# A change to a kernel

A Trainium2 kernel in Tile. Each change is traced through the code before it is run; then its result is given, and at the end why.

## The inputs

From the reference program:

~~~python
D_MODEL = 2048
BATCH = 1
SEQ = 256
DEPTH = 1
CHUNK = 64
LEFT_CHUNKS = 8
BAND = LEFT_CHUNKS + 1
N_HEADS = 16
HEAD_DIM = 64
ATTN_WIDTH = N_HEADS * HEAD_DIM
MAX_REL = 128
POOL_WINDOWS = (2, 4, 8, 16)
N_POOL_GROUPS = len(POOL_WINDOWS)
POOL_WIDTH = D_MODEL // 2
POOL_GROUP = POOL_WIDTH // N_POOL_GROUPS
IN_WIDTH = 3 * ATTN_WIDTH + POOL_WIDTH + 2 * D_MODEL
D_FF = ((8 * D_MODEL + 3 * 256 - 1) // (3 * 256)) * 256
EPS = 1e-6
NEG_INF = -1e30
D_MIX = D_MODEL
NSA_HEADS = 8
NSA_KV_HEADS = 2
NSA_GROUP = NSA_HEADS // NSA_KV_HEADS
NSA_HEAD_DIM = 128
NSA_WIDTH = NSA_HEADS * NSA_HEAD_DIM
NSA_KV_WIDTH = NSA_KV_HEADS * NSA_HEAD_DIM
CMP_BLOCK = 32
CMP_STRIDE = 16
SLC_BLOCK = 64
SLC_TOP_N = 16
WINDOW = 512
SLC_QBLK = 64
WIN_QBLK = 128
RWKV_WIDTH = D_MIX - NSA_WIDTH
RWKV_HEAD_DIM = 64
RWKV_HEADS = RWKV_WIDTH // RWKV_HEAD_DIM
DECAY_LORA = 64
AAA_LORA = 64
SHIFT_COLS = 3 * RWKV_WIDTH + DECAY_LORA + AAA_LORA
NUM_BUCKETS = 32
MAX_DISTANCE = 1024
def setup_inputs(seed=0):
    out = dict(first_inputs(seed))
    for name, value in second_inputs(seed + 1).items():
        if name != "x":
            out[name + "_2"] = value
    return out
def setup_inputs(seed=0):
    import zlib
    import numpy as np
    out = dict(_drawn_inputs(seed))
    spreads = {}
    factors = {'norm_mix': 3.164,
     'rel_bias': 4.624,
     'pool_scale': 3.52,
     'cmp_pos_k_2': 27.11,
     'cmp_pos_v_2': 3.566,
     'rwkv_ln_b_2': 3.88,
     'norm_ffn': 8.0}
    for name, (base, spread) in spreads.items():
        noise = np.random.default_rng([zlib.crc32(name.encode()), seed]).standard_normal(out[name].shape)
        drawn = base * np.exp(spread * noise) if base else spread * noise
        out[name] = __import__('jax').numpy.asarray(drawn.astype(out[name].dtype))
    for name, factor in factors.items():
        out[name] = (out[name] * factor).astype(out[name].dtype)
    return out
~~~

## The kernel

This version passes the check below. Parts that the changes do not touch are left out, as marked.

~~~python
import math
from collections import deque
from contextlib import ExitStack
import concourse.bass as bass
import concourse.tile as tile
from concourse import mybir
from concourse._compat import with_exitstack
F32 = mybir.dt.float32
F32R = mybir.dt.float32r
I32 = mybir.dt.int32
AF = mybir.ActivationFunctionType
OP = mybir.AluOpType
AX = mybir.AxisListType
PSUM = bass.MemoryType.PSUM
DRAM = bass.MemoryType.DRAM
P = 128
S = 256
D = 2048
KD = D // P
D_FF = 5632
KF = D_FF // P
EPS = 1e-6
GN_EPS = 64e-5
NEG = -1e30
BUCKET_LO = [0, 1, 2, 3, 4, 5, 6, 7, 8, 9, 10, 11, 12, 13, 14, 15, 16, 21, 27, 35, 46, 59, 77, 99, 128, 166, 216, 256]
CMP_N = 15
@with_exitstack
def block_kernel(ctx: ExitStack, tc: tile.TileContext, I: dict, out: bass.AP):
    nc = tc.nc
    consts = ctx.enter_context(tc.tile_pool(name="consts", bufs=1))
    wpool = ctx.enter_context(tc.tile_pool(name="w", bufs=3))
    psum = ctx.enter_context(tc.tile_pool(name="psum", bufs=2, space=PSUM))
    dpool = ctx.enter_context(tc.tile_pool(name="dram", bufs=1, space=DRAM))
    cur = {}
    def slot(*shape, dt=F32):
        n = 1
        for s in shape[1:]:
            n *= s
        t = cur["slots"].tile([P, 512], dt, name="sl")
        v = t[:shape[0], :n]
        if len(shape) == 3:
            v = v.rearrange("p (a b) -> p a b", a=shape[1])
        elif len(shape) == 4:
            v = v.rearrange("p (a b c) -> p a b c", a=shape[1], b=shape[2])
        return v
    def small(n, name="sm", bufs=8):
        return consts.tile([P, n], F32, name=name, bufs=bufs)
    def pside():
        return psum.tile([P, 512], F32, name="ps", bufs=4)
    def bc(ap2, n):
        return ap2[:, None, :].to_broadcast([ap2.shape[0], n, ap2.shape[1]])
    def rev(ap):
        dims = [list(d) for d in ap.ap]
        st, n = dims[-1]
        dims[-1] = [-st, n]
        return bass.AP(tensor=ap.tensor, offset=ap.offset + st * (n - 1), ap=dims)
    def pad3(ap2, n):
        return ap2[:, :, None].to_broadcast([ap2.shape[0], ap2.shape[1], n])
    jp = consts.tile([P, 129], I32)
    nc.gpsimd.iota(jp, pattern=[[1, 129]], base=0, channel_multiplier=-1)
    ident = consts.tile([P, P], F32)
    nc.vector.tensor_scalar(ident, jp[:, :P], 0.0, None, op0=OP.is_equal)
    ones = consts.tile([P, P], F32)
    nc.vector.memset(ones, 1.0)
    epsc = consts.tile([P, 2], F32)
    nc.vector.memset(epsc[:, 0:1], EPS)
    nc.vector.memset(epsc[:, 1:2], GN_EPS)
    PF = 3
    class Block:
        pass
    blocks = []
    def add_block(src, nk, nc_, mm, conv=True, pre=None, need=(), side=0.0, after=None):
        b = Block()
        b.src, b.nk, b.nc, b.mm, b.conv, b.pre, b.need, b.side, b.after = src, nk, nc_, mm, conv, pre, need, side, after
        blocks.append(b)
    def load(b):
        n = b.nk * b.nc
        t = wpool.tile([P, 1024], F32, name="raw", bufs=4)
        b.raw = t[:, :n].rearrange("p (k n) -> p k n", k=b.nk)
        nc.sync.dma_start(b.raw, b.src)
    def conv(b):
        if not b.conv:
            return
        n = b.nk * b.nc
        h = wpool.tile([P, 1024], F32R, name="hi", bufs=3)
        l = wpool.tile([P, 1024], F32R, name="lo", bufs=3)
        b.hi = h[:, :n].rearrange("p (k n) -> p k n", k=b.nk)
        b.lo = l[:, :n].rearrange("p (k n) -> p k n", k=b.nk)
        nc.scalar.copy(b.hi, b.raw)
        nc.vector.tensor_sub(b.lo, b.raw, b.hi)
    sides = deque()
    debt = [0.0]
    def advance(ns):
        debt[0] += ns
        while debt[0] > 0 and sides:
            g = sides[0]
            try:
                debt[0] -= next(g)
            except StopIteration:
                sides.remove(g)
        if not sides:
            debt[0] = 0.0
    def finish(g):
        for _ in g:
            pass
        if g in sides:
            sides.remove(g)
    def run_blocks():
        n = len(blocks)
        for i in range(min(PF, n)):
            load(blocks[i])
        conv(blocks[0])
        for i, b in enumerate(blocks):
            if i + 1 < n:
                conv(blocks[i + 1])
            if i + PF < n:
                load(blocks[i + PF])
            for g in b.need:
                finish(g())
            if b.pre:
                b.pre()
            b.mm(b)
            if b.after:
                b.after()
            if b.side:
                advance(b.side)
    def wview(w, r0, nk, c0, ncols):
        return w[r0:r0 + nk * P, c0:c0 + ncols].rearrange("(k p) n -> p k n", p=P)
    def gemm_ws(w, KT, c0, ncols, xop, evac, kb=4, side=0.0, need=()):
        st = {}
        npair = (ncols + P - 1) // P
        def mk(k0, nk):
            def mm(b):
                if k0 == 0:
                    st["ps"] = psum.tile([P, 2, 512], F32, name="acc")
                ps = st["ps"]
                for c in range(npair):
                    m = min(P, ncols - c * P)
                    for k in range(nk):
                        kk = k0 + k
                        cs = slice(c * P, c * P + m)
                        x = xop(kk)
                        nc.tensor.matmul(ps[:m, c], b.hi[:, k, cs], x, start=(kk == 0), stop=False,
                                         skip_group_check=True)
                        nc.tensor.matmul(ps[:m, c, :S], b.lo[:, k, cs], x[:, :S], start=False, stop=(kk == KT - 1),
                                         skip_group_check=True)
                if k0 + nk == KT:
                    evac(ps)
            return mm
        for k0 in range(0, KT, kb):
            nk = min(kb, KT - k0)
            add_block(wview(w, k0 * P, nk, c0, ncols), nk, ncols, mk(k0, nk), side=side, need=need if k0 == 0 else ())
    def gemm_xs(w, KT, c0, ncols, xop, evac, kb, side=0.0, need=(), pre=None):
        st = {}
        def mk(k0, nk):
            def mm(b):
                if k0 == 0:
                    st["ps"] = psum.tile([P, 2, 512], F32, name="acc")
                ps = st["ps"]
                for t in range(2):
                    o = ps[:, t, :ncols]
                    for k in range(nk):
                        kk = k0 + k
                        x = xop(kk)
                        xh = x[:, t * P:(t + 1) * P]
                        xl = x[:, S + t * P:S + (t + 1) * P]
                        nc.tensor.matmul(o, xh, b.hi[:, k], start=(kk == 0), stop=False, skip_group_check=True)
                        nc.tensor.matmul(o, xh, b.lo[:, k], start=False, stop=False, skip_group_check=True)
                        nc.tensor.matmul(o, xl, b.hi[:, k], start=False, stop=(kk == KT - 1), skip_group_check=True)
                if k0 + nk == KT:
                    evac(ps)
            return mm
        for k0 in range(0, KT, kb):
            nk = min(kb, KT - k0)
            add_block(wview(w, k0 * P, nk, c0, ncols), nk, ncols, mk(k0, nk), side=side, need=need if k0 == 0 else (),
                      pre=pre if k0 == 0 else None)
    def ev_add(ps, m=P, n=2):
        t = slot(m, n, S)
        nc.scalar.copy(t, ps[:m, :n, S:])
        nc.vector.tensor_add(t, ps[:m, :n, :S], t)
        return t
    def split(dst, src, scale=None):
        if scale is None:
            nc.scalar.copy(dst[..., :S], src)
            nc.vector.tensor_sub(dst[..., S:], src, dst[..., :S])
        else:
            nc.scalar.activation(dst[..., :S], src, AF.Copy, scale=scale)
            nc.vector.scalar_tensor_tensor(dst[..., S:], src, scale, dst[..., :S], op0=OP.mult, op1=OP.subtract)
    def rsqrt(dst, src, n_eps=0):
        nc.scalar.activation(dst, src, AF.Sqrt, bias=epsc[:dst.shape[0], n_eps:n_eps + 1])
        nc.vector.reciprocal(dst, dst)
    xpool = ctx.enter_context(tc.tile_pool(name="xp", bufs=1))
    xres = xpool.tile([P, KD, S], F32, name="xres")
    def new_xop():
        return xpool.tile([P, KD, 512], F32R, name="xop")
    p1 = ExitStack()
    un = p1.enter_context(tc.tile_pool(name="un1", bufs=5))
    cur["slots"] = p1.enter_context(tc.tile_pool(name="sl1", bufs=12))
    def unit(dt=F32, *shape):
        t = un.tile([P, 4096], dt, name="unit")
        if len(shape) == 2:
            return t.rearrange("p (a b) -> p a b", a=shape[0])
        return t
# ... lines 204 to 210 left out
    vt = consts.tile([P, 120], F32)
    mu = consts.tile([P, 25], F32)
# ... lines 213 to 229 left out
    def vec(nme, k):
        return vt[:, vo[nme] + k:vo[nme] + k + 1]
# ... lines 232 to 234 left out
        ps = pside()
# ... lines 236 to 248 left out
    R1 = consts.tile([P, S], F32, name="R", bufs=2)
    ps = pside()
    for t in range(2):
        nc.tensor.transpose(ps[:, t * P:(t + 1) * P], rst[:, t:t + 1].to_broadcast([P, P]), ident)
    nc.vector.tensor_copy(R1, ps[:, :S])
    R1b = bc(R1, 2)
    tz1 = dpool.tile([16, 384], F32, name="tz1")
    tz2 = dpool.tile([8, 384], F32, name="tz2")
# ... lines 257 to 262 left out
    ps = pside()
# ... lines 264 to 267 left out
    ps = pside()
    nc.tensor.matmul(ps[:16, 0:128], rbT[:, 16:32], anti, start=True, stop=True)
    nc.tensor.matmul(ps[:16, 128:256], rbT[:, 0:16], anti, start=False, stop=True, skip_group_check=True)
    e1 = slot(P, 384)
    nc.vector.tensor_copy(e1[:16, 0:128], rb[:16, 256:257].to_broadcast([16, 128]))
    nc.vector.tensor_copy(e1[:16, 128:384], ps[:16, :256])
    nc.gpsimd.dma_start(tz1, e1[:16])
    tb = slot(P, 8)
    nc.gpsimd.dma_start(tb[:32], I["rel_bias_table_2"])
    ps = pside()
# ... lines 278 to 282 left out
    for b in range(27):
        lo, hi = BUCKET_LO[b], BUCKET_LO[b + 1]
        m0, m1 = 255 - (hi - 1), 255 - lo + 1
        nc.vector.tensor_copy(e2[:8, m0:m1], tbT[:8, b:b + 1].to_broadcast([8, m1 - m0]))
    nc.gpsimd.dma_start(tz2, e2[:8])
    def toeplitz(tz, h0, n):
        return bass.AP(tensor=tz.tensor, offset=tz.offset + h0 * 384, ap=[[1, P], [384, n], [1, S]])
# ... lines 290 to 294 left out
    def x1op(k):
        return xop1[:, k]
    def ev_u(j):
        def f(ps):
            s = ev_add(ps)
            nc.vector.tensor_mul(uT[:, 2 * j:2 * j + 2], s, R1b)
        return f
    def ev_q(j):
        def f(ps):
            s = ev_add(ps)
            for t in range(2):
                ts = slice(t * P, (t + 1) * P)
                nc.vector.scalar_tensor_tensor(rev(qT[:, 2 * j:2 * j + 2, ts]), s[:, :, ts], 0.125, R1b[:, :, ts],
                                               op0=OP.mult, op1=OP.mult)
        return f
    def ev_k(j):
        def f(ps):
            s = ev_add(ps)
            nc.vector.tensor_mul(kT[:, 2 * j:2 * j + 2], s, R1b)
        return f
    def ev_v(c):
        def f(ps):
            for t in range(2):
                nc.scalar.activation(vn[:, t, c * 512:(c + 1) * 512], ps[:, t], AF.Copy, scale=rst[:, t:t + 1])
        return f
# ... lines 320 to 328 left out
    def pool_diff():
        io = slot(P, S)
        nc.gpsimd.iota(io, pattern=[[1, S]], base=1, channel_multiplier=0, allow_small_or_imprecise_dtypes=True)
        for g in range(4):
            w = 2 << g
            cnt = slot(P, S)
            nc.vector.tensor_scalar(cnt, io, float(w), None, op0=OP.min)
            nc.vector.reciprocal(cnt, cnt)
            u = uT[:, 2 * g:2 * g + 2]
            s = u
            st = 1
            while st < w:
                t = slot(P, 2, S)
                nc.vector.tensor_copy(t[:, :, :st], s[:, :, :st])
                nc.vector.tensor_add(t[:, :, st:], s[:, :, st:], s[:, :, :S - st])
                s = t
                st *= 2
                yield 150.0
            d = slot(P, 2, S)
            nc.vector.tensor_mul(d, s, bc(cnt, 2))
            d2 = slot(P, 2, S)
            nc.vector.tensor_sub(d2, d, u)
            split(dop[:, 2 * g:2 * g + 2], d2)
            yield 150.0
    pool_gen = pool_diff()
    def start_pool():
        sides.append(pool_gen)
    blocks[4 * 4 - 1].after = start_pool
    yb = unit(F32R, 8, 512)
    pw = I["pool_w"][0].rearrange("g c e -> (g c) e")
    def pool_mm(gg):
        def mm(b):
            for g in range(2):
                gi = 2 * gg + g
                ps = psum.tile([P, 2, 512], F32, name="acc")
                for c in range(2):
                    cs = slice(c * P, (c + 1) * P)
                    for k in range(2):
                        x = dop[:, 2 * gi + k]
                        nc.tensor.matmul(ps[:, c], b.hi[:, 2 * g + k, cs], x, start=(k == 0), stop=False,
                                         skip_group_check=True)
                        nc.tensor.matmul(ps[:, c, :S], b.lo[:, 2 * g + k, cs], x[:, :S], start=False, stop=(k == 1),
                                         skip_group_check=True)
                s = ev_add(ps)
                for c in range(2):
                    split(yb[:, 2 * gi + c], s[:, c], vec("pool_scale", 2 * gi + c))
        return mm
    for gg in range(2):
        add_block(wview(pw, gg * 512, 4, 0, 256), 4, 256, pool_mm(gg), need=(lambda: pool_gen,) if gg == 0 else ())
    def attention():
        W = {}
        def scores(hp):
# ... lines 381 to 385 left out
            for h in range(2):
                hs = slice(64 * h, 64 * h + 64)
                pz = pside()
                nc.tensor.matmul(pz[:, :S], qT[hs, hp, P:], kT[hs, hp], start=True, stop=True)
                nc.tensor.matmul(pz[:, S:S + P], qT[hs, hp, :P], kT[hs, hp, :P], start=False, stop=True,
                                 skip_group_check=True)
                nc.vector.tensor_add(s1[:, h], pz[:, :S], bt[:, h])
# ... lines 393 to 418 left out
        def pv_(hp):
            ta, tb_ = W.pop(hp)
            po = pside()
            for h in range(2):
                hs = slice(64 * h, 64 * h + 64)
                cs = slice((2 * hp + h) * 64, (2 * hp + h) * 64 + 64)
                nc.tensor.matmul(po[hs, :S], vn[:, 0, cs], ta[:, h], start=True, stop=False, skip_group_check=True)
                nc.tensor.matmul(po[hs, P:S], vn[:, 1, cs], tb_[:, h], start=False, stop=True, skip_group_check=True)
            o_ = slot(P, S)
            for t in range(2):
# ... lines 429 to 431 left out
        for i in range(10):
            if i < 8:
                scores(i)
                yield 1300.0
            if 1 <= i < 9:
                transposes(i - 1)
                yield 700.0
            if i >= 2:
                pv_(i - 2)
                yield 1300.0
    att_gen = attention()
    ya = unit(F32R, 8, 512)
# ... lines 444 to 446 left out
    def ev_gate(store, j):
        def f(ps):
            s = ev_add(ps)
            nc.vector.tensor_mul(s, s, R1b)
            nc.scalar.activation(s, s, AF.Tanh, scale=0.5)
            store[j] = s
        return f
    def ev_bb(j):
        def f(ps):
            s = ev_add(ps)
            nc.vector.scalar_tensor_tensor(mb[:, 2 * j:2 * j + 2], th_b.pop(j), 1.0, s, op0=OP.add, op1=OP.mult)
        return f
    mgs = {}
    def ev_ba(j):
        def f(ps):
            if j == 0:
                mgs[0] = unit(F32R, 8, 512)
                mgs[1] = unit(F32R, 8, 512)
            s = ev_add(ps)
            nc.vector.scalar_tensor_tensor(s, th_a.pop(j), 1.0, s, op0=OP.add, op1=OP.mult)
            nc.vector.tensor_add(s, s, mb[:, 2 * j:2 * j + 2])
            split(mgs[j // 4][:, 2 * (j % 4):2 * (j % 4) + 2], s, 0.5)
        return f
    nb0 = len(blocks)
    for j in range(8):
        gemm_ws(w_in, KD, 6144 + 256 * j, 256, x1op, ev_gate(th_b, j), side=1000.0)
        gemm_ws(w_b, 8, 256 * j, 256, lambda k: yb[:, k], ev_bb(j), side=1000.0)
    blocks[nb0].pre = lambda: sides.append(att_gen)
    for j in range(8):
        gemm_ws(w_in, KD, 4096 + 256 * j, 256, x1op, ev_gate(th_a, j), side=1000.0)
        gemm_ws(w_a, 8, 256 * j, 256, lambda k: ya[:, k], ev_ba(j), need=(lambda: att_gen,) if j == 0 else ())
    xop2 = []
    acc = consts.tile([P, S], F32, name="sqacc", bufs=2)
    def sq_acc(acc, src, first):
        q = slot(P, 2, S)
        nc.scalar.activation(q, src, AF.Square)
        if first:
            nc.gpsimd.tensor_add(acc, q[:, 0], q[:, 1])
        else:
            nc.gpsimd.tensor_add(acc, acc, q[:, 0])
            nc.gpsimd.tensor_add(acc, acc, q[:, 1])
    def ev_out(j):
        def f(ps):
            if j == 0:
                xop2.append(new_xop())
            s = ev_add(ps)
            xv = xres[:, 2 * j:2 * j + 2]
            nc.vector.tensor_add(xv, s, xv)
            for k in range(2):
                split(xop2[0][:, 2 * j + k], xres[:, 2 * j + k], vec("norm_ffn", 2 * j + k))
            sq_acc(acc, xv, j == 0)
        return f
# ... lines 499 to 502 left out
    def begin_ffn():
        p1.close()
        p2 = cur["p2"] = ExitStack()
        cur["un2"] = p2.enter_context(tc.tile_pool(name="un2", bufs=1))
        cur["slots"] = p2.enter_context(tc.tile_pool(name="sl2", bufs=7))
        for i in range(6):
            hid[i] = cur["un2"].tile([P, 8 if i < 5 else 4, 512], F32R, name=f"hid{i}")
    def make_r2():
        ps = pside()
        nc.tensor.matmul(ps[:, :S], ones, acc, start=True, stop=True)
        r = consts.tile([P, S], F32, name="R", bufs=2)
        nc.vector.tensor_scalar(r, ps[:, :S], 1.0 / D, None, op0=OP.mult)
        rsqrt(r, r)
        R2[0] = bc(r, 2)
    zg = {}
    def ev_g(j):
        def f(ps):
            s = ev_add(ps)
            if j == 0:
                make_r2()
            z = s
            nc.vector.tensor_mul(z, s, R2[0])
            t = slot(P, 2, S)
            nc.scalar.activation(t, z, AF.Tanh, scale=0.5)
            nc.vector.scalar_tensor_tensor(z, t, 1.0, z, op0=OP.add, op1=OP.mult)
            nc.vector.tensor_mul(z, z, R2[0])
            zg[j] = z
        return f
    def ev_up(j):
        def f(ps):
            s = ev_add(ps)
            z = zg.pop(j)
            nc.vector.tensor_mul(z, z, s)
            k = 2 * j
            split(hid[k // 8][:, k % 8:k % 8 + 2], z, 0.5)
        return f
    nb = len(blocks)
    w_gu = I["w_gate_up"][0]
    for j in range(KF // 2):
        gemm_ws(w_gu, KD, 256 * j, 256, lambda k: xop2[0][:, k], ev_g(j))
        gemm_ws(w_gu, KD, D_FF + 256 * j, 256, lambda k: xop2[0][:, k], ev_up(j))
    blocks[nb].pre = begin_ffn
    xop3 = []
    acc2 = consts.tile([P, S], F32, name="sqacc", bufs=2)
    acc3 = consts.tile([P, S], F32, name="sqacc3")
# ... lines 548 to 564 left out
    B2 = {}
    w2in = I["w_in_2"][0]
    CQ, CKV, CG, CZA, CF, CZB = 0, 1024, 2560, 2584, 3608, 6808
    h0d = dpool.tile([S, D], F32, name="h0d")
    def begin_b2():
        cur["p2"].close()
        p3 = cur["p3"] = ExitStack()
        pp = cur["pp"] = p3.enter_context(tc.tile_pool(name="p3", bufs=1))
        cur["slots"] = p3.enter_context(tc.tile_pool(name="sl3", bufs=36))
        B2["mix"] = xres
        B2["started"] = set()
    def x3op(k):
        return xop3[0][:, k]
    def make_r3():
        ps = pside()
        nc.tensor.matmul(ps[:, :S], ones, acc2, start=True, stop=True)
        nc.tensor.matmul(ps[:, S:], ones, acc3, start=False, stop=True, skip_group_check=True)
        r1 = slot(P, S)
        nc.vector.tensor_scalar(r1, ps[:, :S], 1.0 / D, None, op0=OP.mult)
# ... lines 584 to 589 left out
        r = consts.tile([P, S], F32, name="R", bufs=2)
# ... lines 591 to 593 left out
        ps = pside()
# ... lines 595 to 601 left out
    def h0_rows():
        for t in range(2):
            for c in range(4):
                ps = pside()
                for k in range(4):
                    nc.tensor.transpose(ps[:, k * P:(k + 1) * P], xres[:, 4 * c + k, t * P:(t + 1) * P], ident)
                s = slot(P, 512)
                nc.scalar.activation(s, ps, AF.Copy, scale=B2["rn"][:, t:t + 1])
                nc.gpsimd.dma_start(h0d[t * P:(t + 1) * P, c * 512:(c + 1) * 512], s)
                yield 450.0
    def ev_kc(key):
        def f(ps):
            s = ev_add(ps)
            B2[key] = s
            nc.vector.tensor_mul(s, s, B2["Rb"])
        return f
    def ev_sw(i):
        def f(ps):
            s = ev_add(ps)
            if "kS" not in B2:
                B2["kS"] = [slot(P, 2, S), slot(P, 2, S)]
            for g in range(2):
                nc.vector.tensor_mul(B2["kS"][g][:, i], s[:, g], B2["R"])
        return f
    def ev_vn(key):
        def f(ps):
            B2[key] = slot(P, 2, S)
            for t in range(2):
                nc.scalar.activation(B2[key][:, t], ps[:, t, :S], AF.Copy, scale=B2["rr"][:, t:t + 1])
        return f
    def rr_nat():
        ps = pside()
        for t in range(2):
            nc.tensor.transpose(ps[:, t * P:(t + 1) * P], B2["R"][:, t * P:(t + 1) * P], ident)
        rr = small(2, "rr")
        nc.vector.tensor_copy(rr, ps[:, :S].rearrange("p (t n) -> p t n", t=2)[:, :, 0])
        B2["rr"] = rr
    def ev_gates(ps):
# ... lines 640 to 651 left out
        G6 = cur["pp"].tile([P, 8, 6], F32, name="G6")
# ... lines 653 to 655 left out
    def ev_q2(j):
        def f(ps):
            s = ev_add(ps)
            q = slot(P, 2, S)
            for t in range(2):
                ts = slice(t * P, (t + 1) * P)
                nc.vector.scalar_tensor_tensor(rev(q[:, :, ts]), s[:, :, ts], 128 ** -0.5, B2["Rb"][:, :, ts],
                                               op0=OP.mult, op1=OP.mult)
            B2["q", j] = q
        return f
    def cmp_setup():
        pz = pside()
        pp = cur["pp"]
        for i, nme in enumerate(("cmp_pos_k_2", "cmp_pos_v_2")):
            t = slot(P, P)
            nc.gpsimd.dma_start(t[:32], I[nme][0])
            nc.tensor.transpose(pz[:, 32 * i:32 * i + 32], t[:32], ident[:32, :32])
        pos = slot(P, 2, 32)
        nc.vector.tensor_copy(pos, pz[:, :64].rearrange("p (a b) -> p a b", a=2))
        B2["pos"] = pos
    def cmp_blocks(i):
        src = B2.pop(("kc", i))
        B2["kx", i] = []
        for hf in range(2):
            t = slot(P, 16, 30)
            for g in range(2):
                base = src[:, g, 16 * hf:]
                v = bass.AP(tensor=base.tensor, offset=base.offset, ap=[list(base.ap[0]), [1, 16], [16, CMP_N]])
                nc.vector.tensor_add(t[:, :, g * CMP_N:(g + 1) * CMP_N], v,
                                     pad3(B2["pos"][:, i, 16 * hf:16 * hf + 16], CMP_N))
            B2["kx", i].append(t)
    def cmp_mm(i, half):
        def mm(b):
            if half == 0:
                B2["cps", i] = psum.tile([P, 2, 512], F32, name="acc")
                cmp_blocks(i)
            ps = B2["cps", i]
            kx = B2["kx", i]
            for k in range(8):
                c = 8 * half + k
                nc.tensor.matmul(ps[:30, 0, :P], kx[c // 16][:, c % 16], b.raw[:, k], start=(c == 0), stop=(c == 31))
            if half == 3:
                z = slot(30, P)
                nc.scalar.copy(z, ps[:30, 0, :P])
                th = slot(30, P)
                nc.scalar.activation(th, z, AF.Tanh, scale=0.5)
                nc.vector.scalar_tensor_tensor(z, th, 1.0, z, op0=OP.add, op1=OP.mult)
                nc.vector.tensor_scalar(z, z, 0.5, None, op0=OP.mult)
                pt = pside()
                nc.tensor.transpose(pt[:, :30], z, ident[:30, :30])
                zt = slot(P, 30)
                nc.vector.tensor_copy(zt, pt[:, :30])
                w2 = slot(P, P)
                nc.gpsimd.dma_start(w2, I["cmp_k_w2_2" if i == 0 else "cmp_v_w2_2"][0])
                po = pside()
                if i == 0:
                    nc.tensor.matmul(po[:, :30], w2, zt, start=True, stop=True)
                    B2["kcT"] = slot(P, 30)
                    nc.vector.tensor_copy(B2["kcT"], po[:, :30])
                else:
                    B2["vc"] = slot(CMP_N, 2, P)
                    for g in range(2):
                        nc.tensor.matmul(po[:CMP_N, g * P:(g + 1) * P], zt[:, g * CMP_N:(g + 1) * CMP_N], w2,
                                         start=(g == 0), stop=True, skip_group_check=True)
                    nc.vector.tensor_copy(B2["vc"], po[:CMP_N, :S].rearrange("p (g d) -> p g d", g=2))
        return mm
    def nsa():
        W = {}
        kS, kcT, vc, G6 = B2["kS"], B2["kcT"], B2["vc"], B2["G6"]
        def scores(h):
# ... lines 726 to 732 left out
            nc.tensor.matmul(pc[:, 0:CMP_N], q[:, P:], kcT[:, g * CMP_N:(g + 1) * CMP_N], start=True, stop=True)
            nc.tensor.matmul(pc[:, 16:23], q[:, :P], kcT[:, g * CMP_N:g * CMP_N + 7], start=False, stop=True,
                             skip_group_check=True)
            bt = slot(P, S)
# ... lines 737 to 749 left out
            nc.vector.tensor_reduce(m[:, 5:6], sc0, axis=AX.X, op=OP.max, negate=True)
            nc.vector.tensor_scalar(m, m, 1e29, None, op0=OP.min)
            rs = small(6, "rs2")
            for i, v in enumerate((sa[:, 0], sa[:, 1], sbv[:, 0], sbv[:, 1], sc1, sc0)):
# ... lines 754 to 780 left out
        def pv_(h):
# ... lines 782 to 785 left out
            for a, v in enumerate((B2["vs"], B2["vw"])):
                nc.tensor.matmul(po[:, :S], v[:, 0, gs], t0[:, a], start=(a == 0), stop=False, skip_group_check=True)
                nc.tensor.matmul(po[:, P:S], v[:, 1, gs], t1[:, a * P:(a + 1) * P], start=False, stop=False,
                                 skip_group_check=True)
            nc.tensor.matmul(po[:, P:S], vc[:, g], t1[:CMP_N, S:S + P], start=False, stop=False, skip_group_check=True)
            nc.tensor.matmul(po[:, :P], vc[:7, g], t1[:7, S + P:], start=False, stop=True, skip_group_check=True)
            o_ = slot(P, 1, S)
            for t in range(2):
# ... lines 794 to 796 left out
        for i in range(10):
            if i < 8:
                scores(i)
                yield 2000.0
            if 1 <= i < 9:
                transposes(i - 1)
                yield 900.0
            if i >= 2:
                pv_(i - 2)
                yield 1700.0
    def put_mix(i, n, src):
        dst = B2["mix"][:, i:i + n]
        if i in B2["started"]:
            nc.vector.tensor_mul(dst, src, dst)
        else:
            for j in range(n):
                B2["started"].add(i + j)
            nc.vector.tensor_copy(dst, src)
    def ev_z(i):
        def f(ps):
            s = ev_add(ps)
            nc.vector.tensor_mul(s, s, B2["Rb"])
            t = slot(P, 2, S)
            nc.scalar.activation(t, s, AF.Tanh, scale=0.5)
            nc.vector.scalar_tensor_tensor(s, t, 1.0, s, op0=OP.add, op1=OP.mult)
            nc.vector.tensor_scalar(s, s, 0.5, None, op0=OP.mult)
            put_mix(i, 2, s)
        return f
    def rwkv_consts():
        pp = cur["pp"]
        trix = pp.tile([P, 129], F32, name="trix")
        ref = small(1, "ref")
        nc.vector.tensor_scalar(ref, jp[:, 0:1], -63.0, None, op0=OP.is_ge)
        nc.vector.tensor_scalar(trix, jp, 1.0, ref, op0=OP.is_ge, op1=OP.subtract)
        mk = pp.tile([P, 512], F32, name="mk")
# ... lines 832 to 838 left out
        E = {}
        lm = pp.tile([P, 3, P], F32, name="lm")
        e16 = pp.tile([P, P], F32, name="e16")
        b64 = pp.tile([P, P], F32R, name="b64")
        sh = slot(P, 512, dt=I32)
        for l in range(4, 8):
# ... lines 845 to 849 left out
            nc.gpsimd.iota(row, pattern=[[1, P // b], [0, b]], base=0, channel_multiplier=0,
                           allow_small_or_imprecise_dtypes=True)
            e = slot(P, P) if l != 4 else e16
            nc.vector.tensor_scalar(e, row, pf, None, op0=OP.is_equal)
            if l == 6:
# ... lines 855 to 860 left out
        B2.update(trix=trix, mk=mk, lm=lm, e16=e16, b64=b64)
# ... lines 862 to 868 left out
        B2.update(w2=w2, a2=a2)
    def shift_mix(ps, n, m0):
        s = ev_add(ps, P, n)
        zt = cur["slots"].tile([P, 520], F32, name="sz", bufs=3)
        z = zt[:, :n * 260].rearrange("p (a b) -> p a b", a=n)
        nc.vector.memset(z[:, :, 0:1], 0.0)
        nc.vector.tensor_mul(z[:, :, 1:S + 1], s, bc(B2["R"], n))
        d = s
        nc.vector.tensor_sub(d, z[:, :, 0:S], z[:, :, 1:S + 1])
        for i in range(n):
            nc.vector.scalar_tensor_tensor(d[:, i], d[:, i], mu[:, m0 + i:m0 + i + 1], z[:, i, 1:S + 1],
                                           op0=OP.mult, op1=OP.add)
        return d
# ... lines 882 to 898 left out
    def ev_f(which, g):
        def f(ps):
            B2["f", which, g] = shift_mix(ps, 2, which * 8 + 2 * g)
        return f
    def rwkv_group(g):
        trix, mk, lm, e16, b64, ld = (B2[n] for n in ("trix", "mk", "lm", "e16", "b64", "ld"))
        r, k, v = (B2.pop(("f", i, g)) for i in range(3))
        H = [(p, h) for p in range(2) for h in range(2)]
        def hs(h):
            return slice(64 * h, 64 * h + 64)
        def head_sum(src):
            h_, l_ = slot(P, 2, S, dt=F32R), slot(P, 2, S, dt=F32R)
            nc.scalar.copy(h_, src)
            nc.vector.tensor_sub(l_, src, h_)
            pz = pside().rearrange("p (a b) -> p a b", a=2)
            nc.tensor.matmul(pz, b64, h_, start=True, stop=False)
            nc.tensor.matmul(pz, b64, l_, start=False, stop=True)
            return pz
        pz = pside().rearrange("p (a b) -> p a b", a=2)
# ... lines 918 to 920 left out
        am = slot(P, 2, S)
        for p in range(2):
            nc.scalar.activation(am[:, p], pz[:, p], AF.Tanh, scale=0.5, bias=B2["a0h"][:, 2 * g + p:2 * g + p + 1])
        nc.vector.tensor_scalar(am, am, 0.5, -0.5, op0=OP.mult, op1=OP.add)
        yield 900.0
        kx = slot(P, 2, S)
        for p in range(2):
# ... lines 928 to 934 left out
        nc.vector.tensor_mul(kx, kx, q)
        yield 900.0
        bb = slot(P, 2, S)
        nc.vector.scalar_tensor_tensor(bb, am, 1.0, kx, op0=OP.add, op1=OP.mult)
# ... lines 939 to 947 left out
        nc.vector.tensor_mul(bon, pz, v)
        yield 900.0
        ra = cur["slots"].tile([P, 2, 2, 2, P], F32, name="ra", bufs=2)
        bt, kt = slot(P, 2, S), slot(P, 2, S)
        wst = small(2, "wst")
        for p in range(2):
            pz = pside()[:, :258].rearrange("p (c t) -> p c t", c=2)
            for c in range(2):
                nc.tensor.matmul(pz[:, c], ld[c, g // 2][:, (2 * (g % 2) + p) * P:(2 * (g % 2) + p + 1) * P], trix, start=(c == 0),
                                 stop=True, skip_group_check=True)
            e1 = slot(P, 258)
            e2 = slot(P, 258)
            e1v = e1.rearrange("p (c t) -> p c t", c=2)
            e2v = e2.rearrange("p (c t) -> p c t", c=2)
            nc.scalar.activation(e1v, pz, AF.Exp)
            nc.scalar.activation(e2v, pz, AF.Exp, scale=-1.0)
            def ch(x):
                return x[:, p].rearrange("p (c t) -> p c t", c=2)
            nc.vector.tensor_mul(ra[:, p, :, 0], ch(r), e1v[:, :, 1:])
            nc.vector.scalar_tensor_tensor(ra[:, p, :, 1], ch(kx), -1.0, e1v[:, :, :P], op0=OP.mult, op1=OP.mult)
            nc.vector.tensor_mul(ch(bt), ch(bb), e2v[:, :, 1:])
            nc.vector.tensor_mul(ch(kt), ch(kp), e2v[:, :, 1:])
            nc.vector.tensor_mul(wst[:, p:p + 1], e1v[:, 0, 128:129], e2v[:, 1, 0:1])
            yield 500.0
        vnat = slot(P, 2, S)
        pz = pside().rearrange("p (a b) -> p a b", a=2)
        for c in range(2):
            for p in range(2):
                nc.tensor.transpose(pz[:, c, p * P:(p + 1) * P], v[:, p, c * P:(c + 1) * P], ident)
        nc.scalar.copy(vnat, pz)
        bkn = slot(P, 2, S)
        pz = pside().rearrange("p (a b) -> p a b", a=2)
        for i, t in enumerate((bt, kt)):
            for p in range(2):
                nc.tensor.transpose(pz[:, i, p * P:(p + 1) * P], t[:, p, :P], ident)
        nc.scalar.copy(bkn, pz)
        yield 900.0
        AM = {}
        M, Mt = {}, {}
        dg = slot(P, 8, 16)
        for c in range(2):
            A = cur["slots"].tile([P, 4, 512], F32, name="am", bufs=2)
            for i, (p, h) in enumerate(H):
                pz = pside()
                for j, t in enumerate((bt, kt)):
                    nc.tensor.matmul(pz[:, 256 * j:256 * j + 256], t[hs(h), p, c * P:(c + 1) * P],
                                     ra[hs(h), p, c].rearrange("p a t -> p (a t)"), start=(j == 0), stop=True,
                                     skip_group_check=True)
                nc.vector.tensor_mul(A[:, i], pz, mk)
                AM[c, p, h] = A[:, i]
                yield 900.0
            d = slot(P, 4, 16, 8)
            ev = e16.rearrange("p (b c) -> p c b", b=8)[:, None].to_broadcast([P, 4, 16, 8])
            nc.vector.tensor_mul(d, A[:, :, P:2 * P].rearrange("p q (b c) -> p q c b", b=8), ev)
            nc.vector.tensor_reduce(dg[:, 4 * c:4 * c + 4], d, axis=AX.X, op=OP.add)
        z1 = dpool.tile([8, P, 16], F32, name="z1", bufs=2)
        nc.gpsimd.dma_start(z1.rearrange("q s c -> s q c"), dg)
        zb = slot(64, 16, 16)
        nc.gpsimd.dma_start(zb, z1.rearrange("q (b r) c -> (q b) r c", r=16))
        mi = slot(64, 2, 256)
        mv = mi[:, 0].rearrange("p (r c) -> p r c", r=16)
        nc.gpsimd.memset(mi[:, 0], 0.0)
        nc.gpsimd.memset(mi[:, 0, 0:256:17], 1.0)
        nc.vector.tensor_copy(mv[:, 1, 0:1], zb[:, 0, 1:2])
        yield 100.0
        for i in range(2, 16):
            tm = slot(64, i, i)
            nc.vector.tensor_mul(tm, zb[:, :i, i][:, None, :].to_broadcast([64, i, i]),
                                 mv[:, :i, :i].rearrange("p j c -> p c j"))
            nc.vector.tensor_reduce(mv[:, i, :i], tm, axis=AX.X, op=OP.add)
        nc.vector.tensor_copy(mi[:, 1].rearrange("p (c r) -> p c r", c=16), mv.rearrange("p r c -> p c r"))
        z2 = dpool.tile([2, 8, P, 16], F32, name="z2", bufs=2)
        nc.gpsimd.dma_start(z2.rearrange("x q (b r) c -> (q b) x (r c)", r=16), mi)
        dm = slot(P, 2, 8, 16)
        for x in range(2):
            nc.gpsimd.dma_start(dm[:, x], z2[x].rearrange("q s c -> s q c"))
        eb = e16.rearrange("p (b c) -> p b c", b=8)
        for c in range(2):
            M[c], Mt[c] = slot(P, 4, P), slot(P, 4, P)
            for x, t in enumerate((M[c], Mt[c])):
                for q_ in range(4):
                    dv = dm[:, x, 4 * c + q_]
                    nc.gpsimd.tensor_mul(t[:, q_].rearrange("p (b c) -> p b c", b=8),
                                         dv[:, None, :].to_broadcast([P, 8, 16]), eb)
        yield 100.0
        for l in range(3):
            Y = {}
            for c in range(2):
                pz = pside().rearrange("p (a b) -> p a b", a=4)
                for i, (p, h) in enumerate(H):
                    nc.tensor.matmul(pz[:, i], AM[c, p, h][:, P:2 * P], M[c][:, i], start=(i == 0), stop=True,
                                     skip_group_check=True)
                Y[c] = slot(P, 4, P)
                nc.vector.tensor_mul(Y[c], pz, bc(lm[:, l], 4))
                yield 900.0
            for c in range(2):
                pm = pside().rearrange("p (a b) -> p a b", a=4)
                if l < 2:
                    for i in range(4):
                        nc.tensor.matmul(pm[:, i], Mt[c][:, i], Y[c][:, i], start=(i == 0), stop=True,
                                         skip_group_check=True)
                    nc.vector.tensor_add(M[c], pm, M[c])
                else:
                    for i in range(4):
                        nc.tensor.matmul(pm[:, i], Y[c][:, i], Mt[c][:, i], start=(i == 0), stop=True,
                                         skip_group_check=True)
                    nc.vector.tensor_add(Mt[c], pm, Mt[c])
                yield 900.0
            if l < 2:
                for c in range(2):
                    pt = pside().rearrange("p (a b) -> p a b", a=4)
                    for i in range(4):
                        nc.tensor.transpose(pt[:, i], M[c][:, i], ident)
                    nc.scalar.copy(Mt[c], pt)
                    yield 450.0
        y = slot(P, 2, S)
        st = None
        for c in range(2):
            rhs = slot(P, 4, 64)
            for h in range(2):
                pz = pside()[:, :P].rearrange("p (a b) -> p a b", a=2)
                for p in range(2):
                    nc.tensor.matmul(pz[:, p], AM[c, p, h][:, 384:512], vnat[:, c, p * P + 64 * h:p * P + 64 * h + 64],
                                     start=(p == 0), stop=(c == 0), skip_group_check=True)
                    if c:
                        nc.tensor.matmul(pz[:, p], ra[hs(h), p, c, 1], st[hs(h), p], start=False, stop=True,
                                         skip_group_check=True)
                nc.scalar.copy(rhs[:, h::2], pz)
            yield 900.0
            pz = pside()[:, :S].rearrange("p (a b) -> p a b", a=4)
            for i in range(4):
                nc.tensor.matmul(pz[:, i], Mt[c][:, i], rhs[:, i], start=(i == 0), stop=True, skip_group_check=True)
            U = slot(P, 4, 64)
            nc.scalar.copy(U, pz)
            yield 900.0
            if c == 0:
                ps_ = pside()[:, :P].rearrange("p (a b) -> p a b", a=2)
                for i, (p, h) in enumerate(H):
                    cs = slice(p * P + 64 * h, p * P + 64 * h + 64)
                    nc.tensor.matmul(ps_[hs(h), p], bkn[:, 0, cs], U[:, i], start=(p == 0), stop=False,
                                     skip_group_check=True)
                    nc.tensor.matmul(ps_[hs(h), p], bkn[:, 1, cs], vnat[:, 0, cs], start=False, stop=True,
                                     skip_group_check=True)
                st = slot(P, 2, 64)
                nc.vector.tensor_mul(st, ps_, pad3(wst, 64))
                yield 900.0
            pz = pside()[:, :S].rearrange("p (a b) -> p a b", a=2)
            for i, (p, h) in enumerate(H):
                A = AM[c, p, h]
                cs = slice(p * P + 64 * h, p * P + 64 * h + 64)
                nc.tensor.matmul(pz[hs(h), p], vnat[:, c, cs], A[:, 256:384], start=(p == 0), stop=False,
                                 skip_group_check=True)
                if c:
                    nc.tensor.matmul(pz[hs(h), p], st[hs(h), p], ra[hs(h), p, c, 0], start=False, stop=False,
                                     skip_group_check=True)
                nc.tensor.matmul(pz[hs(h), p], U[:, i], A[:, 0:P], start=False, stop=True, skip_group_check=True)
            nc.scalar.copy(y[:, :, c * P:(c + 1) * P], pz)
            yield 1300.0
        pz = head_sum(y)
        yc = slot(P, 2, S)
        nc.vector.scalar_tensor_tensor(yc, pz, -1.0 / 64, y, op0=OP.mult, op1=OP.add)
        q = slot(P, 2, S)
        nc.scalar.activation(q, yc, AF.Square)
        yield 900.0
        pz = head_sum(q)
        nc.scalar.activation(q, pz, AF.Sqrt, scale=1.0 / 64, bias=epsc[:, 1:2])
        nc.vector.reciprocal(q, q)
        nc.vector.tensor_mul(yc, yc, q)
        for p in range(2):
            nc.vector.tensor_scalar(yc[:, p], yc[:, p], vec("rwkv_ln_w_2", 2 * g + p), vec("rwkv_ln_b_2", 2 * g + p),
                                    op0=OP.mult, op1=OP.add)
        nc.vector.tensor_add(yc, yc, bon)
        put_mix(8 + 2 * g, 2, yc)
        yield 900.0
    nb = len(blocks)
    SD = 2600.0
    gemm_ws(w2in, KD, CF + 3072, 128, x3op, lambda ps: (make_r3(), ev_wa(ps)), kb=8)
    blocks[nb].pre = lambda: (begin_b2(), rwkv_consts())
    gens = {}
    def start(key, make):
        def f():
            gens[key] = make()
            sides.append(gens[key])
        return f
    def a0h():
        t = cur["pp"].tile([P, 8], F32, name="a0h")
        o_ = vo["rwkv_a0_2"]
        nc.vector.tensor_scalar(t, vt[:, o_:o_ + 8], 0.5, None, op0=OP.mult)
        B2["a0h"] = t
        rr_nat()
        start("h0", h0_rows)()
    blocks[-1].after = a0h
    def feats(g, sd):
        for which in range(3):
            gemm_ws(w2in, KD, CF + which * 1024 + 256 * g, 256, x3op, ev_f(which, g), side=sd)
        blocks[-1].after = start(("g", g), lambda: rwkv_group(g))
    feats(0, 1000.0)
    gemm_ws(w2in, KD, CKV, 256, x3op, ev_kc(("kc", 0)), side=SD)
    gemm_ws(w2in, KD, CKV + 256, 256, x3op, ev_kc(("kc", 1)), side=SD)
    blocks[-1].after = cmp_setup
    for i, nme in enumerate(("cmp_k_w1_2", "cmp_v_w1_2")):
        for half in range(4):
            add_block(wview(I[nme][0], half * 8 * P, 8, 0, P), 8, P, cmp_mm(i, half), conv=False, side=1000.0)
    gemm_ws(w2in, KD, CKV + 512, 256, x3op, ev_sw(0), side=SD)
    gemm_ws(w2in, KD, CKV + 1024, 256, x3op, ev_sw(1), side=SD)
    gemm_xs(w2in, KD, CKV + 768, 256, x3op, ev_vn("vs"), 4, side=SD)
    gemm_xs(w2in, KD, CKV + 1280, 256, x3op, ev_vn("vw"), 4, side=SD)
    gemm_ws(w2in, KD, CG, 24, x3op, ev_gates, kb=16, side=SD)
    for j in range(4):
        gemm_ws(w2in, KD, CQ + 256 * j, 256, x3op, ev_q2(j), side=SD)
    blocks[-1].after = start("nsa", nsa)
    feats(1, SD)
    for j in range(4):
        gemm_ws(w2in, KD, CZA + 256 * j, 256, x3op, ev_z(2 * j), side=SD)
    feats(2, SD)
    feats(3, SD)
    for j in range(4):
        gemm_ws(w2in, KD, CZB + 256 * j, 256, x3op, ev_z(8 + 2 * j), side=SD)
    F = {}
    def begin_out():
        while sides:
            advance(1e9)
        cur["p3s"] = None
        xm = new_xop()
        F["xm"] = xm
        for k in range(0, KD, 2):
            split(xm[:, k:k + 2], B2["mix"][:, k:k + 2])
        F["ss"] = small(8, "fss")
    def ev_fin(c):
        def f(ps):
            cs = slice(c * 512, (c + 1) * 512)
            pg = slot(P, 512)
            g = I["post_norm_g_2"]
            nc.gpsimd.dma_start(pg, bass.AP(tensor=g.tensor, offset=g.offset + c * 512, ap=[[0, P], [1, 512]]))
            for t in range(2):
                h0 = slot(P, 512)
                nc.gpsimd.dma_start(h0, h0d[t * P:(t + 1) * P, cs])
                F["h", t, c] = h0
                jk = slot(P, 512)
                nc.scalar.activation(jk, ps[:, t], AF.Square, accum_out=F["ss"][:, 4 * t + c:4 * t + c + 1])
                y = slot(P, 512)
                nc.vector.tensor_mul(y, ps[:, t], pg)
                F["y", t, c] = y
            if c == 3:
                s2 = small(2, "fs2")
                nc.vector.tensor_reduce(s2, F["ss"].rearrange("p (t c) -> p t c", t=2), axis=AX.X, op=OP.add)
                nc.vector.tensor_scalar(s2, s2, 1.0 / D, None, op0=OP.mult)
                rsqrt(s2, s2)
                for t in range(2):
                    for cc in range(4):
                        y = F["y", t, cc]
                        nc.vector.scalar_tensor_tensor(y, y, s2[:, t:t + 1], F["h", t, cc], op0=OP.mult, op1=OP.add)
                        nc.sync.dma_start(out[0, t * P:(t + 1) * P, cc * 512:(cc + 1) * 512], y)
        return f
    nb = len(blocks)
    for c in range(4):
        gemm_xs(I["w_out_2"][0], KD, 512 * c, 512, lambda k: F["xm"][:, k], ev_fin(c), 2)
    blocks[nb].pre = begin_out
    run_blocks()
    cur["p3"].close()
_INS = ["x", "norm_mix", "w_in", "rel_bias", "pool_w", "pool_scale", "w_branch_a", "w_branch_b", "w_out", "norm_ffn",
        "w_gate_up", "w_down", "norm_final", "pre_norm_g_2", "w_in_2", "rel_bias_table_2", "cmp_pos_k_2",
# ... lines 1210 to 1212 left out
def kernel(**inputs):
    import numpy as _np
    import concourse.bacc as _bacc
    from concourse.bass_utils import run_bass_kernel_spmd as _run
    nc = _bacc.Bacc("TRN2", target_bir_lowering=False, num_devices=1)
    arrays, args = {}, {}
    for name in _INS:
        a = _np.ascontiguousarray(inputs[name])
        arrays[f"in_{name}_dram"] = a
        args[name] = nc.dram_tensor(f"in_{name}_dram", a.shape, mybir.dt.from_np(a.dtype), kind="ExternalInput").ap()
    o = nc.dram_tensor("out_0_dram", (1, S, D), F32, kind="ExternalOutput").ap()
# ... lines 1224 to 1228 left out
~~~

## The check

Each version is built for the chip and then run in the instruction-level simulator with its race detector on. The run must end, and the outputs must be finite and agree with the reference within bounds. A version can fail by a data race, a semaphore race, a deadlock, NaN or inf, wrong values, a read of memory that it has not written, or a refusal by the build. The simulator fills memory that was never written with NaN and refuses most reads of bytes that still belong to an earlier tile. Tile gives a tile its slot at its first write; tiles of one tag take their slots in the order in which the code first writes them, while other ready work may be reordered; a deadlock over slots is found when the kernel is built.

## Change 1, to the kernel above

~~~diff
--- before.py
+++ after.py
@@ -65,7 +65,8 @@
     epsc = consts.tile([P, 2], F32)
     nc.vector.memset(epsc[:, 0:1], EPS)
     nc.vector.memset(epsc[:, 1:2], GN_EPS)
-    PF = 3
+    PF = 5
+    CA = 2
     class Block:
         pass
     blocks = []
@@ -89,17 +90,25 @@
         nc.scalar.copy(b.hi, b.raw)
         nc.vector.tensor_sub(b.lo, b.raw, b.hi)
     sides = deque()
-    debt = [0.0]
-    def advance(ns):
-        debt[0] += ns
-        while debt[0] > 0 and sides:
-            g = sides[0]
-            try:
-                debt[0] -= next(g)
-            except StopIteration:
-                sides.remove(g)
-        if not sides:
-            debt[0] = 0.0
+    ready = {}
+    clock = [0.0]
+    def step(g):
+        r = next(g)
+        pe, lat = r if isinstance(r, tuple) else (r, 0.0)
+        clock[0] += pe
+        ready[id(g)] = clock[0] + lat
+        return pe
+    def advance(ns, width=2):
+        while ns > 0:
+            for g in list(sides)[:width]:
+                if ready.get(id(g), 0.0) <= clock[0]:
+                    try:
+                        ns -= step(g)
+                    except StopIteration:
+                        sides.remove(g)
+                    break
+            else:
+                return
     def finish(g):
         for _ in g:
             pass
@@ -109,10 +118,11 @@
         n = len(blocks)
         for i in range(min(PF, n)):
             load(blocks[i])
-        conv(blocks[0])
+        for i in range(min(CA, n)):
+            conv(blocks[i])
         for i, b in enumerate(blocks):
-            if i + 1 < n:
-                conv(blocks[i + 1])
+            if i + CA < n:
+                conv(blocks[i + CA])
             if i + PF < n:
                 load(blocks[i + PF])
             for g in b.need:
@@ -120,6 +130,7 @@
             if b.pre:
                 b.pre()
             b.mm(b)
+            clock[0] += 2.54 * b.nk * b.nc
             if b.after:
                 b.after()
             if b.side:
@@ -1004,12 +1015,12 @@
         nc.gpsimd.dma_start(z1.rearrange("q s c -> s q c"), dg)
         zb = slot(64, 16, 16)
         nc.gpsimd.dma_start(zb, z1.rearrange("q (b r) c -> (q b) r c", r=16))
+        yield 0.0, 9000.0
         mi = slot(64, 2, 256)
         mv = mi[:, 0].rearrange("p (r c) -> p r c", r=16)
         nc.gpsimd.memset(mi[:, 0], 0.0)
         nc.gpsimd.memset(mi[:, 0, 0:256:17], 1.0)
         nc.vector.tensor_copy(mv[:, 1, 0:1], zb[:, 0, 1:2])
-        yield 100.0
         for i in range(2, 16):
             tm = slot(64, i, i)
             nc.vector.tensor_mul(tm, zb[:, :i, i][:, None, :].to_broadcast([64, i, i]),
@@ -1025,11 +1036,11 @@
         for c in range(2):
             M[c], Mt[c] = slot(P, 4, P), slot(P, 4, P)
             for x, t in enumerate((M[c], Mt[c])):
-                for q_ in range(4):
-                    dv = dm[:, x, 4 * c + q_]
-                    nc.gpsimd.tensor_mul(t[:, q_].rearrange("p (b c) -> p b c", b=8),
-                                         dv[:, None, :].to_broadcast([P, 8, 16]), eb)
-        yield 100.0
+                dv = dm[:, x, 4 * c:4 * c + 4]
+                nc.gpsimd.tensor_mul(t.rearrange("p q (b c) -> p q b c", b=8),
+                                     dv[:, :, None, :].to_broadcast([P, 4, 8, 16]),
+                                     eb[:, None].to_broadcast([P, 4, 8, 16]))
+        yield 0.0, 14000.0
         for l in range(3):
             Y = {}
             for c in range(2):
@@ -1039,7 +1050,7 @@
                                      skip_group_check=True)
                 Y[c] = slot(P, 4, P)
                 nc.vector.tensor_mul(Y[c], pz, bc(lm[:, l], 4))
-                yield 900.0
+                yield 900.0, 1500.0
             for c in range(2):
                 pm = pside().rearrange("p (a b) -> p a b", a=4)
                 if l < 2:
@@ -1052,14 +1063,14 @@
                         nc.tensor.matmul(pm[:, i], Y[c][:, i], Mt[c][:, i], start=(i == 0), stop=True,
                                          skip_group_check=True)
                     nc.vector.tensor_add(Mt[c], pm, Mt[c])
-                yield 900.0
+                yield 900.0, 1500.0
             if l < 2:
                 for c in range(2):
                     pt = pside().rearrange("p (a b) -> p a b", a=4)
                     for i in range(4):
                         nc.tensor.transpose(pt[:, i], M[c][:, i], ident)
                     nc.scalar.copy(Mt[c], pt)
-                    yield 450.0
+                    yield 450.0, 1500.0
         y = slot(P, 2, S)
         st = None
         for c in range(2):
@@ -1166,8 +1177,11 @@
     F = {}
     def begin_out():
         while sides:
-            advance(1e9)
-        cur["p3s"] = None
+            for g in list(sides):
+                try:
+                    step(g)
+                except StopIteration:
+                    sides.remove(g)
         xm = new_xop()
         F["xm"] = xm
         for k in range(0, KD, 2):
~~~

### Trace

1. The diff in order.
 - `PF` goes 3→5 and `CA = 2` is new: touches tag `raw` (4 bufs) and tags `hi`, `lo` (3 bufs each).
 - `advance` loses the `debt` carry, gains `ready`, `clock` and `width=2`: alters which side generators run, and when. Tags `sl`, `ps`, `am`, `ra`, `z1`, `z2` are affected.
 - `run_blocks` converts `CA` blocks up front and adds `2.54 * b.nk * b.nc` to the clock per block.
 - In `rwkv_group`, yields move and become tuples; the four gpsimd multiplies per matrix become one 4-D multiply.
 - `begin_out` steps all remaining sides in turn instead of calling `advance(1e9)`, and drops `cur["p3s"]`.

2. `raw`: the prologue loads blocks 0..4 into 4 slots. Does load 4 lock up? It needs raw 0 released, which takes only `conv(blocks[0])` on ACT and DVE; neither waits for load 4. Middle trip i: `load(blocks[i + 5])` needs a `raw` slot, and raw i+1 can give it: its reader is `conv(i+1)`, already written, or, for the `conv=False` cmp blocks, `mm(i+1)`, which comes later in the code but needs only raw i+1 and earlier work. Only loads and the final output stores sit on that DMA queue. No cycle.

3. `hi`/`lo`: at trip i, `conv(i+2)` needs a third slot while i and i+1 are held; i-1 was released by `mm(i-1)`, written before. Three slots are exactly enough. On the last trips `i + CA < n` stops the conversions.

4. The gpsimd multiply: `t` is [128,4,128] viewed as [128,4,8,16]; `dv` is `dm[:, x, 4c:4c+4]` = [128,4,16], broadcast to [128,4,8,16]; `eb[:, None]` has the same shape. All operands are SBUF, and a 4-dim view of this kind is also used by the DVE multiply into `d`. Same values as the loop of four.

5. Tuple yields: `step` unpacks them, and `finish` ignores values. `ready` is keyed by `id(g)`; `gens`, `pool_gen` and `att_gen` keep the generators alive, so the keys stay distinct.

6. Can two `rwkv_group` generators now be open together? Formerly only `sides[0]` ran until it ended. Now, when the first is not ready, the second is stepped. The tag limits that matter: `name="am", bufs=2`, with two `A` tiles per group; `pside` has `bufs=4`. The printed yields give this course per group: 900, 900, 900, 500, 500, 900, eight of 900 (one per `pz` multiplied into `A`), then (0, 9000), (0, 14000), sixteen steps in the `l` loop with latency 1500, then the tail. Some lines of the head are left out; a further yield there would shift counts slightly.

7. Number blocks from the last block of `feats(1)` = 0. Each block adds 2601 to the clock (4·256·2.54). `nsa` starts at the last `CQ` block; its 24 steps, at least 2600 per block, end at about block 11, so g1 runs alone from block 0. g1: blocks 0..3 carry the head and seven `A` steps, block 4 the last one and (0, 9000). Four blocks later, block 8, comes (0, 14000); block 14 starts the `l` loop, one step per block because of the 1500 latency, through block 29; the tail takes blocks 30..32.

8. `feats(2)` is blocks 17..28, so g2 starts at block 28 while g1 is open. Block 28: g1 one step, g2 two of 900. Block 29: g1 one step, g2 900, 500, 500. Blocks 30..32: g1 is ready each time and takes the budget. g2 has then written its `ra` (second of 2 bufs) but no `A`. Block 33 ends g1, and g2 goes on. This overlap closes: no third `am` tile is live.

9. g2 then: block 33 the vnat step and two `A` steps, blocks 34 and 35 the other six, block 36 (0, 9000). Three blocks give 7803 < 9000; block 40 gives 10404, so g2 steps there to (0, 14000).

10. Block 40 is the last of `feats(3)` (29..40), whose `after` starts g3. `sides` = [g2, g3]. g2 is not ready for 14000, so g3 takes the budget: block 40, three of 900. Block 41: 500, 500, 900 and the first `A` step. Block 42: clock about 10700 past g2's step, still below 14000, so g3 takes three more `A` steps.

11. What does g3's `A` wait for? `nc.vector.tensor_mul(A[:, i], pz, mk)` with i = 0 is the first write of the third `am` tile. Both slots hold g2's `A` for c=0 and c=1. g2 still reads them: `AM[c, p, h][:, P:2 * P]` in the `l` loop, `AM[c, p, h][:, 384:512]` and `A[:, 0:P]` in the tail. The earlier of the two is released only after the tail's c=0 matmuls of g2. So the four multiplies of g3 are held back.

12. What do those multiplies hold? Each reads its own `pz = pside()`. The matmuls into the four `pz` need only `bt`, `kt` and `ra`; g3's `ra` takes the slot that g1 freed, so they run. Four `ps` tiles are written and unread: all 4 slots of the tag are occupied.

13. Block 43: the clock passes 14000 and g2 steps its `l` loop: `pz = pside().rearrange(...)` needs a `ps` slot. Tiles of one tag are first written in code order, and these four of g3 stand before it. g2 needs a `ps` slot that frees after g3's multiplies; those need an `am` slot that frees after g2's tail, which needs `ps` slots. A cycle. Reordering of ready work does not break it, since nothing in the ring is ready.

14. Does it depend on the uncertain counts? If g3 had fewer than four `A` steps before g2's first `l` step, g2 would still take one step per block with 1500 latency over sixteen steps, and g3 takes the rest of each budget, so g3 reaches its fourth `pz` long before g2's tail. Even the round robin in `begin_out` alternates the two. The hidden lines would have to hold g3's fourth `pz` back until g2's tail, about twenty blocks.

15. Other places: `sl` (36 slots) carries two groups at the overlap, but `ev_wa` and parts of the group are left out, so the total cannot be formed. `begin_out` empties `sides` before `B2["mix"]` is read, so no group's result is missed there.

16. Weighing: loads, conversions and the merged multiply close. The certain fault is the ring between `am` (2 slots) and `ps` (4 slots) once g2 and g3 overlap; it is a slot cycle met when the schedule is built, ahead of any numeric result. The forecast is a deadlock.

Verdict before the run: it deadlocks (chance of passing: 5 in 100).

### Result

The version deadlocked.

~~~text
DeadlockException: Deadlock detected!
Tile xop_17149 (needed by I-17150, InstTensorCopy from kernel.py::195) is waiting for a slot of tag 'xop' (without tag= or offset=, a tile's tag is its name) of pool 'xp' (bufs=1); all of that tag's slots are held by xop_9852.
Tile acc_16593 (needed by I-16594, InstMatmult from kernel.py::154) is waiting for a slot of tag 'acc' (without tag= or offset=, a tile's tag is its name) of pool 'psum' (bufs=2); all of that tag's slots are held by acc_16212, acc_16404.
Tile hi_16617 (needed by I-16619, InstTensorCopy from kernel.py::90) is waiting for a slot of tag 'hi' (without tag= or offset=, a tile's tag is its name) of pool 'w' (bufs=3); all of that tag's slots are held by hi_16462, hi_16490, hi_16587.
Tile raw_16650 (needed by I-16651, InstDMACopy from kernel.py::81) is waiting for a slot of tag 'raw' (without tag= or offset=, a tile's tag is its name) of pool 'w' (bufs=4); all of that tag's slots are held by raw_16466, raw_16494, raw_16591, raw_16621.
Tile am_16272 (needed by I-16276, InstTensorTensor from kernel.py::1007) is waiting for a slot of tag 'am' (without tag= or offset=, a tile's tag is its name) of pool 'sl3' (bufs=2); all of that tag's slots are held by am_15889, am_15931.
Tile ps_16333 (needed by I-16334, InstMatmult from kernel.py::1049) is waiting for a slot of tag 'ps' (without tag= or offset=, a tile's tag is its name) of pool 'psum' (bufs=4); all of that tag's slots are held by ps_16273, ps_16299, ps_16303, ps_16307.
If the tiles on a line above must be live at the same time, raise bufs= for their tag or give some of them another tag.
  line 1238, in kernel: with tile.TileContext(nc) as tc:
~~~

## Trying a fix

Steps 11 to 13 found this ring: am_16272, g3's third `A`, waits for am_15889 and am_15931 of g2. The four held `ps` tiles, ps_16273 to ps_16307, are g3's `pz`; ps_16333 is g2's `l`-loop tile. The other waits queue behind it.

~~~diff
--- before.py
+++ after.py
@@ -994,4 +994,6 @@
         nc.scalar.copy(bkn, pz)
         yield 900.0
+        while gens.get(("g", g - 1)) in sides:
+            yield 0.0, 1500.0
         AM = {}
         M, Mt = {}, {}
~~~

A group now writes no `A` or its `pz` until the previous group has left `sides`, so all `am` readers come earlier in code. Each waiting yield carries a latency, so `advance` returns; `begin_out` still steps both generators and ends. No buffer grows. The head still overlaps. The remaining risk is the `sl` total with left-out tiles, or a later fault hidden by this one; a pass is likely. Chance of passing: 84 in 100.

The patched version passed the check.

The run confirms that the gate cures the fault for the check; it was not run on a chip. "g3's third `A`" is inexact: by step 11 it is g3's first `A`, the third `am` tile. "The other waits queue behind it" and the group numbers are only likely, resting on left-out lines. The overlap from the first `A` on is given up, a little past need: the gate also spans the earlier group's closing steps after its last `AM` read.

## Why change 1 failed

The deciding rule is in the check's text: tiles of one tag are first written in code order. The `ps` tile that the earlier group needs therefore cannot pass those written for the later group.

In the kernel before the change, `advance` and `begin_out` stepped only `sides[0]` until it ended, so no two groups had `A` tiles open together.

On a chip. The build stops while the instructions are being ordered, so no program exists and nothing reaches a chip.

The trace in hindsight. Steps 11 to 13 decided it: the message shows the ring that they describe.

A figure in step 7 is false: in its own numbering `nsa` starts at block -12 and, by the printed yields, takes its last step at block -1, the eleventh block of `feats(1)`, not at "about block 11". The conclusion that g1 runs alone from block 0 stands.

Steps 7 to 10 rest on left-out lines of the group's head and of `nsa`, and the message does not name which groups met. The result settles the doubt of step 14: two groups did overlap before the earlier one could clear. The failing run leaves open the `sl` total of step 15; the patched version's pass shows only that `sl` suffices in that version's own order.

To carry over. When a change lets two generators of one kind interleave, count the tiles of each tag that one generator holds across its yields against `bufs`, and check whether the second can fill another shared tag that the first still needs.
